# A change to a kernel

A Trainium2 kernel in Tile. Each change is traced through the code before it is run; then its result is given, and at the end why.

## The inputs

From the reference program:

~~~python
D_MODEL = 2048
BATCH = 1
SEQ = 512
DEPTH = 1
ML_HEADS = 8
ML_QK_DIM = D_MODEL // 2 // ML_HEADS
ML_V_DIM = D_MODEL // ML_HEADS
ML_QK_WIDTH = ML_HEADS * ML_QK_DIM
ML_WIDTH = ML_HEADS * ML_V_DIM
GATE_SOFTCAP = 15.0
DN_HEADS = 16
DN_HEAD_DIM = D_MODEL // DN_HEADS
DN_WIDTH = DN_HEADS * DN_HEAD_DIM
CONV_WIDTH = 4
CHUNK = 64
NORM_EPS = 1e-6
IN_SIZES = (ML_QK_WIDTH, ML_QK_WIDTH, ML_WIDTH, ML_WIDTH, ML_WIDTH, ML_HEADS, ML_HEADS,
            3 * DN_WIDTH, DN_WIDTH, DN_HEADS, DN_HEADS,
            D_MODEL, D_MODEL)
IN_DIM = sum(IN_SIZES)
OUT_DIM = ML_WIDTH + DN_WIDTH
kernel_name = "hybrid_mlstm_gdn_gated_merge"
_drawn_inputs = setup_inputs
def setup_inputs(seed: int = 0) -> dict:
    key = jax.random.key(seed)
    ks = jax.random.split(key, 13)
    x = jax.random.normal(ks[0], (BATCH, SEQ, D_MODEL), jnp.float32)
    norm_w = 1.0 + 0.05 * jax.random.normal(ks[1], (DEPTH, D_MODEL), jnp.float32)
    w_in = jax.random.normal(ks[2], (DEPTH, D_MODEL, IN_DIM), jnp.float32) * D_MODEL ** -0.5
    ml_i_bias = 0.1 * jax.random.normal(ks[3], (DEPTH, ML_HEADS), jnp.float32)
    ml_f_bias = 3.0 + 0.5 * jax.random.normal(ks[4], (DEPTH, ML_HEADS), jnp.float32)
    ml_norm_w = 1.0 + 0.05 * jax.random.normal(ks[5], (DEPTH, ML_WIDTH), jnp.float32)
    dn_conv_w = jax.random.normal(ks[6], (DEPTH, CONV_WIDTH, 3 * DN_WIDTH), jnp.float32) * CONV_WIDTH ** -0.5
    dn_a_log = jnp.log(jax.random.uniform(ks[7], (DEPTH, DN_HEADS), jnp.float32, 1.0, 16.0))
    dt = jnp.exp(jax.random.uniform(ks[8], (DEPTH, DN_HEADS), jnp.float32,
                                    math.log(1e-3), math.log(1e-1)))
    dn_dt_bias = dt + jnp.log(-jnp.expm1(-dt))
    dn_norm_w = 1.0 + 0.05 * jax.random.normal(ks[9], (DEPTH, DN_HEAD_DIM), jnp.float32)
    w_out = jax.random.normal(ks[10], (DEPTH, OUT_DIM, D_MODEL), jnp.float32) * OUT_DIM ** -0.5
    final_norm_w = 1.0 + 0.05 * jax.random.normal(ks[11], (D_MODEL,), jnp.float32)
    return {"x": x, "norm_w": norm_w, "w_in": w_in, "ml_i_bias": ml_i_bias,
            "ml_f_bias": ml_f_bias, "ml_norm_w": ml_norm_w, "dn_conv_w": dn_conv_w,
            "dn_a_log": dn_a_log, "dn_dt_bias": dn_dt_bias, "dn_norm_w": dn_norm_w,
            "w_out": w_out, "final_norm_w": final_norm_w}
def setup_inputs(seed=0):
    import zlib
    import numpy as np
    out = dict(_drawn_inputs(seed))
    spreads = {}
    factors = {'ml_i_bias': 64.0, 'ml_norm_w': 8.0, 'dn_norm_w': 4.613}
    for name, (base, spread) in spreads.items():
        noise = np.random.default_rng([zlib.crc32(name.encode()), seed]).standard_normal(out[name].shape)
        drawn = base * np.exp(spread * noise) if base else spread * noise
        out[name] = __import__('jax').numpy.asarray(drawn.astype(out[name].dtype))
    for name, factor in factors.items():
        out[name] = (out[name] * factor).astype(out[name].dtype)
    return out
~~~

## The kernel

This version passes the check below. Parts that the changes do not touch are left out, as marked.

~~~python
from contextlib import ExitStack
import concourse.bass as bass
import concourse.tile as tile
from concourse import mybir
from concourse.masks import make_identity
from concourse._compat import with_exitstack
F32 = mybir.dt.float32
F32R = mybir.dt.float32r
AF = mybir.ActivationFunctionType
ALU = mybir.AluOpType
PSUM = bass.MemoryType.PSUM
DRAM = bass.MemoryType.DRAM
P = 128
S = 512
NC = S // P
D = 2048
KT = D // P
NB = 256
KP = 2
NO = 512
NRAW, NSPL = 4, 4
RAHEAD, SAHEAD = 4, 3
PRIO = 1500
GFIRST = 2
GNARROW = 4
YNARROW = 4
GLAG = 8
HP = S // 2
KH = KT // 2
KLAST = 4
# ... lines 31 to 33 left out
MLH, DNH = 8, 16
ML_Q, ML_K, ML_V, ML_O, ML_Z = 0, 1024, 2048, 4096, 6144
# ... lines 36 to 39 left out
BS = 32
NSYS = 32
UNITS = [(p, p + 1 if 0 < p < 7 else None) for p in range(8)]
SEVEN = ([("z", ML_Z + c, ML_O + c) for c in range(0, D, NO)]
         + [("s", DN_Z + c, DN_Z + c + NO) for c in range(0, D, 2 * NO)]
         + [("v", ML_V + c, ML_V + c + NO) for c in range(0, D, 2 * NO)]
         + [("g", GATE + c, GATE + c + NO) for c in range(GNARROW * NB, 2 * D, 2 * NO)])
# ... lines 47 to 63 left out
):
    nc = tc.nc
    ctx.enter_context(tc.manual_schedule(engines={mybir.EngineType.PE}))
    V, A, G, T = nc.vector, nc.scalar, nc.gpsimd, nc.tensor
    cp = ctx.enter_context(tc.tile_pool(name="cp", bufs=1))
    wp = ctx.enter_context(tc.tile_pool(name="wp", bufs=4))
    dr = ctx.enter_context(tc.tile_pool(name="dr", bufs=1, space=DRAM))
    rows_d = dr.tile([32, S], F32, tag="rows", name="rows_d")
    h_d = dr.tile([KT, 16, BS, 4, BS], F32, tag="hd", name="h_d")
    hm_d = dr.tile([KT, 16, BS, 4, BS], F32, tag="hmd", name="hm_d")
    tg_d = dr.tile([NC, P, 2 * D], F32, tag="tgd", name="tg_d")
# ... lines 75 to 83 left out
    normc = cp.tile([P, 33], F32, tag="normc", name="normc")
    bia = cp.tile([P, 96], F32, tag="bia", name="bia")
    def load_norms(tp, psp):
        nr = tp.tile([16, P], F32, tag="prow", name="nrow")
        nc.sync.dma_start(nr, norm_w.rearrange("(a p) -> a p", p=P))
        pt = psp.tile([P, 16], F32, tag="wk", name="pprm")
        T.transpose(pt, nr, ident[0:16, 0:16])
        V.tensor_copy(normc[:, 0:16], pt)
    def load_params(tp):
# ... lines 93 to 97 left out
        for i in range(2):
            cr = tp.tile([96, P], F32, tag="crow", name=f"crow{i}", bufs=2)
            nc.sync.dma_start(cr, cv[i * 96:(i + 1) * 96, :])
            crs.append(cr)
        o = 0
        for ap, n in ((ml_i_bias, MLH), (ml_f_bias, MLH), (dn_a_log, DNH), (dn_dt_bias, DNH)):
            nc.sync.dma_start(bia[:, o:o + n], ap.partition_broadcast(P))
            o += n
        return crs, nr
    def turn_taps(crs, nr, psp):
        pt = psp.tile([P, 256], F32, tag="wk", name="pprt")
        T.transpose(pt[:, 192:209], nr, ident[0:17, 0:17])
        for i in range(2):
# ... lines 111 to 117 stand in the diff
    def split_lo(lo, src, hi):
        newest["V"] = V.tensor_tensor(out=lo, in0=src, in1=hi.bitcast(F32), op=ALU.subtract).ins
    def behind(eng):
        return tc.issue_after(newest[eng])
    def add_gates(blocks):
        for b in blocks:
            plan.extend(("i", GATE + b * NB, k) for k in range(0, KT, KP))
    plan = [("i", c, k) for c in (ML_Q, ML_K) for k in range(0, KT, KP)]
    add_gates(range(GFIRST))
    nfront = len(plan)
    for p, h in UNITS:
        for kind, c in (("i", DN_K + p * NB), ("m", h), ("i", DN_V + p * NB), ("i", DN_Q + p * NB)):
            if c is not None:
# ... lines 131 to 138 stand in the diff
    def load_raw():
        kind, c, k = plan[len(raws)]
        if kind == "m":
            qk = w_in[k * P:(k + KP) * P, ML_Q:ML_V].rearrange("(k p) (a n) -> p k a n", p=P, a=2)[:, :, :, c * P:(c + 1) * P]
            src, nk, n = None, KP, NB
        elif kind in "in":
            src, nk, n = (w_in if kind == "i" else w_out)[k * P:(k + KP) * P, c:c + NB], KP, NB
        else:
            src, nk, n = w_out[k * P:(k + 1) * P, c:c + NO], 1, NO
        with tc.high_priority(offset=2 * PRIO if len(raws) > RAHEAD else 0):
            raw = wp.tile([P, nk, n], F32, tag="wr", name="wr", bufs=NRAW)
            if src is None:
                for i in range(KP):
                    nc.sync.dma_start(raw[:, i, :].rearrange("p (a n) -> p a n", a=2), qk[:, i])
            else:
                nc.sync.dma_start(raw, src.rearrange("(k p) n -> p k n", p=P))
        raws.append((raw, nk, n))
    def split_next():
        raw, nk, n = raws[len(parts)]
        with tc.high_priority(offset=2 * PRIO if len(parts) > SAHEAD else 0):
            hi = wp.tile([P, nk, n], F32R, tag="wh", name="wh", bufs=NSPL)
            lo = wp.tile([P, nk, n], F32R, tag="wl", name="wl", bufs=NSPL)
# ... lines 161 to 170 left out
    def prepare(i):
        while len(raws) < min(limit[0], i + RAHEAD + 1):
            load_raw()
        while len(parts) < min(limit[0], i + SAHEAD + 1):
            split_next()
    def next_w(kind, c, k):
        i = used[0]
        assert plan[i] == (kind, c, k)
        used[0] += 1
        prepare(i)
        return parts[i]
    def urgent(level=1):
        return tc.high_priority(offset=level * PRIO)
    clock = {"t": 0}
    active = []
    def start(gen, wait=0):
        active.append([gen, clock["t"] + wait])
    def tick():
        clock["t"] += 1
        for r in list(active):
            if r[1] <= clock["t"]:
                try:
                    r[1] = clock["t"] + (next(r[0]) or 2)
                except StopIteration:
                    active.remove(r)
    up = ctx.enter_context(tc.tile_pool(name="up", bufs=1, side="right"))
    uh = up.tile([P, KT, S], F32R, tag="uh", name="uh")
    ul = up.tile([P, KT * S + 120], F32R, tag="ul", name="ul")[:, 0:KT * S].rearrange("p (k s) -> p k s", s=S)
    sas = ExitStack()
    sap = sas.enter_context(tc.tile_pool(name="sap", bufs=1, side="right"))
    suh, sul = (sap.tile([P, KH, 3, HP], F32R, tag=f"su{n}", name=f"su{n}") for n in "hl")
    pss = ctx.enter_context(ExitStack())
    psj = pss.enter_context(tc.tile_pool(name="psj", bufs=3, space=PSUM))
    psw = pss.enter_context(tc.tile_pool(name="psw", bufs=3, space=PSUM))
    pso = pss.enter_context(tc.tile_pool(name="pso", bufs=2, space=PSUM))
    banks = (((psj, "pj"),) * 3 + ((psw, "wk"),), ((psw, "wk"),) * 2 + ((pso, "o"),) * 2)
    def proj_cm(col0, before=None, kind="i"):
        ps = [psj.tile([P, S], F32, tag="pj", name="pj") for _ in range(2)]
# ... lines 209 to 222 left out
    def proj_tm(col0, kind="i"):
        ps = [psj.tile([P, 2, NB], F32, tag="pj", name="pjt") for _ in range(2)]
# ... lines 225 to 240 left out
    p0 = p0s.enter_context(tc.tile_pool(name="p0", bufs=1))
    HD = D // 2
    xts = []
    for c in range(NC):
        xt = p0.tile([P, D], F32, tag=f"x{c}", name=f"xt{c}")
# ... lines 246 to 248 left out
    for _ in range(2):
# ... lines 250 to 265 left out
            newest["V"] = V.tensor_scalar(out=xts[c][:, 0:HD], in0=xts[c][:, 0:HD], scalar1=rs[:, c:c + 1], scalar2=None,
                                        op0=ALU.mult).ins
        newest["A"] = A.mul(xts[c][:, HD:D], xts[c][:, HD:D], rs[:, c:c + 1]).ins
    for c in range(NC):
        xt = xts[c]
        jk = p0.tile([P, HD], F32, tag="jk", name="jk", bufs=2)
        A.activation(jk, xt[:, 0:HD], AF.Square, accum_out=ss[:, c, 0:1])
        jv = p0.tile([P, HD], F32, tag="jv", name="jv", bufs=2)
        sq["V"] = V.scalar_tensor_tensor(out=jv, in0=xt[:, HD:D], scalar=1.0, in1=xt[:, HD:D], op0=ALU.mult, op1=ALU.mult,
                                         accum_out=ss[:, c, 1:2]).ins
        V.tensor_tensor(out=rs[:, c:c + 1], in0=ss[:, c, 0:1], in1=ss[:, c, 1:2], op=ALU.add)
        V.tensor_scalar(out=rs[:, c:c + 1], in0=rs[:, c:c + 1], scalar1=1.0 / D, scalar2=EPS,
                        op0=ALU.mult, op1=ALU.add)
        G.tensor_tensor(out=rs[:, c:c + 1], in0=rs[:, c:c + 1], in1=mhalf[:, c:c + 1], op=ALU.pow)
# ... lines 280 to 283 left out
        pool, tg = ((psw, "wk"), (pso, "o"))[kt % 2]
        pt = pool.tile([P, S], F32, tag=tg, name="put")
# ... lines 286 to 288 left out
        done["V"] = V.scalar_tensor_tensor(out=ul[:, kt, :], in0=pt, scalar=normc[:, kt:kt + 1],
                                           in1=uh[:, kt, :].bitcast(F32), op0=ALU.mult, op1=ALU.subtract).ins
    UA = 2
    for kt in range(UA):
        make_u(kt)
    pgr = psw.tile([P, S], F32, tag="wk", name="pgr")
# ... lines 295 to 316 left out
            t = wp.tile([P, S], F32, tag="tg", name="qk0", bufs=3)
# ... lines 318 to 320 left out
    ps = proj_cm(ML_Q, before=first_block)
    for kt in range(KT - GLAG, KT):
        gate_products(kt)
    gr0 = wp.tile([112, S], F32, tag="tg", name="gr0", bufs=3)
# ... lines 325 to 328 left out
    sbp = sbs.enter_context(tc.tile_pool(name="sbp", bufs=1))
    s4h, s4l = (sbp.tile([P, KH, HP], F32R, tag=f"s4{n}", name=f"s4{n}") for n in "hl")
    X = sbp.tile([P, 2, 2, NO], F32, tag="X", name="X")
    U1, C22 = ([X[:, q, t, :] for t in range(2)] for q in range(2))
    t2_d = dr.tile([2, KH, P, NO], F32, tag="t2d", name="t2_d")
    def u_sums():
        uf, sf = X[:, 0, :, :], X[:, 1, :, :].rearrange("p a (b n) -> p (a b) n", n=HP)
        a11, a21, a12, a22 = uf[:, 0, 0:HP], uf[:, 0, HP:S], uf[:, 1, 0:HP], uf[:, 1, HP:S]
# ... lines 337 to 356 left out
    def gates():
        rows = [sbp.tile([P, 3, S], F32, tag="wr3", name="grow", bufs=3) for _ in range(3)]
        def row(n, i):
            return rows[i // 3][0:n, i % 3, :]
        pgt = psw.tile([P, NC, 112], F32, tag="wk", name="pgt")
        for c in range(NC):
            T.transpose(pgt[:, c, :], gr0[:, c * P:(c + 1) * P], ident[0:112, 0:112])
        sml = sbp.tile([P, 2, NO], F32, tag="t13", name="sml").rearrange("p a n -> p (a n)")[:, 0:240 * NC]
# ... lines 365 to 367 left out
        V.tensor_tensor(out=gt, in0=gt, in1=pgt[:, :, 64:112], op=ALU.add)
        tb = sml[:, 0, :, 0:16]
        A.activation(tb, gt[:, :, 16:32], AF.Tanh, scale=0.5)
        V.tensor_scalar(out=beta, in0=tb, scalar1=0.5, scalar2=0.5, op0=ALU.mult, op1=ALU.add)
        cf = sml[:, 1, :, 0:16]
        V.tensor_tensor(out=cf, in0=gt[:, :, 0:16], in1=bia[:, 0:16].unsqueeze(1).to_broadcast([P, NC, 16]), op=ALU.add)
        A.activation(cf, cf, AF.Tanh, scale=1.0 / CAP)
        y, e, z, z2, sr, sp = (sml[:, i] for i in range(2, 8))
        V.tensor_scalar(out=y[:, :, 0:8], in0=cf[:, :, 8:16], scalar1=-CAP, scalar2=None, op0=ALU.mult)
        V.tensor_tensor(out=y[:, :, 8:24], in0=gt[:, :, 32:48], in1=bia[:, 32:48].unsqueeze(1).to_broadcast([P, NC, 16]), op=ALU.add)
        V.tensor_scalar(out=cf[:, :, 0:8], in0=cf[:, :, 0:8], scalar1=CAP, scalar2=None, op0=ALU.mult)
        V.scalar_tensor_tensor(out=e, in0=y, scalar=-1.0, in1=y, op0=ALU.mult, op1=ALU.max)
        A.activation(e, e, AF.Exp, scale=-1.0)
        V.tensor_scalar(out=z, in0=e, scalar1=2.0, scalar2=None, op0=ALU.add)
        V.reciprocal(z, z)
        V.tensor_tensor(out=z, in0=z, in1=e, op=ALU.mult)
        V.tensor_tensor(out=z2, in0=z, in1=z, op=ALU.mult)
        V.tensor_scalar(out=sr, in0=z2, scalar1=2.0 / 17.0, scalar2=2.0 / 15.0, op0=ALU.mult, op1=ALU.add)
# ... lines 386 to 388 left out
        V.tensor_tensor(out=sr, in0=sr, in1=z, op=ALU.mult)
        V.scalar_tensor_tensor(out=sp, in0=y, scalar=0.0, in1=sr, op0=ALU.max, op1=ALU.add)
        V.tensor_scalar(out=sp[:, :, 0:8], in0=sp[:, :, 0:8], scalar1=-1.0, scalar2=None, op0=ALU.mult)
        ea = sml[:, 8, 0, 0:16]
        A.activation(ea, bia[:, 16:32], AF.Exp)
        V.scalar_tensor_tensor(out=sp[:, :, 8:24], in0=sp[:, :, 8:24], scalar=-1.0,
                               in1=ea.unsqueeze(1).to_broadcast([P, NC, 16]), op0=ALU.mult, op1=ALU.mult)
# ... lines 396 to 399 left out
        for c in range(NC):
            tsl = slice(c * P, (c + 1) * P)
# ... lines 402 to 410 left out
        br, mr, gam = row(MLH, 4), row(MLH, 5), row(DNH, 6)
# ... lines 412 to 415 left out
        iw, ar, nr, er = row(MLH, 7), ir, br, mr
        V.tensor_tensor(out=ar, in0=ir, in1=br, op=ALU.subtract)
        V.tensor_tensor(out=nr, in0=br, in1=mr, op=ALU.subtract)
# ... lines 419 to 421 left out
        A.activation(er, mr, AF.Exp, scale=-1.0)
# ... lines 423 to 425 left out
        pc = psw.tile([P, NC, 32], F32, tag="wk", name="pc")
        for c in range(NC):
            tsl = slice(c * P, (c + 1) * P)
            T.transpose(pc[:, c, 16:32], gam[:, tsl], ident[0:DNH, 0:DNH])
            T.transpose(pc[:, c, 0:8], ar[:, tsl], ident[0:MLH, 0:MLH])
            T.transpose(pc[:, c, 8:16], er[:, tsl], ident[0:MLH, 0:MLH])
        A.activation(negeg, pc[:, :, 16:32], AF.Exp)
        V.tensor_scalar(out=ngam, in0=pc[:, :, 16:32], scalar1=-1.0, scalar2=None, op0=ALU.mult)
# ... lines 434 to 541 stand in the diff
        def sink(c1, c2, m1, m5, m7, last):
            def out_(ps, c, col):
                o = spare(last)
                with urgent(3):
                    A.activation(o, ps, func, scale=scale)
                nc.scalar.dma_start(dst(c, col), o)
            def late(x_, c, col):
                with behind("A"):
                    if func != AF.Copy:
                        A.activation(x_, x_, func, scale=scale)
                    nc.scalar.dma_start(dst(c, col), x_)
                yield 1
            def end5(t):
                add(m5[t], U1[t], m5[t])
                out_(m5[t], t, c2)
                start(late(C22[t], 2 + t, c2), 1)
            def end7(t):
                add(U1[t], U1[t], m7[t])
                start(late(U1[t], 2 + t, c1), 2)
            return (lambda t: out_(m1[t], t, c1)), end5, end7
        return sink
    def sink_z(c1, c2, m1, m5, m7, last):
        col = c1 - ML_Z
# ... lines 565 to 569 left out
        def end5(t):
            add(m5[t], U1[t], m5[t])
            os_[t] = spare(False)
            with urgent(3):
                A.activation(os_[t], m5[t], AF.Tanh, scale=0.5)
            start(late(zs[t], os_[t], t), 5 + 5 * t)
        def late(z, o, c):
# ... lines 577 to 589 left out
        def end7(t):
            add(U1[t], U1[t], m7[t])
            start(late(U1[t], C22[t], 2 + t), 14 + 5 * t)
        return end1, end5, end7
    def sink_s(c1, c2, m1, m5, m7, last):
        def late(z, c, col):
# ... lines 596 to 598 left out
            with behind("V"):
                V.scalar_tensor_tensor(out=z, in0=th, scalar=1.0, in1=z, op0=ALU.add, op1=ALU.mult)
            yield 2
            with behind("A"):
                nc.scalar.dma_start(gz_d[c, :, col - DN_Z:col - DN_Z + NO], z)
        def out_(ps, t, col, wait):
            z = spare(False)
            with urgent(3):
                A.copy(z, ps)
            start(late(z, t, col), wait + 4 * t)
        def end5(t):
            add(m5[t], U1[t], m5[t])
            out_(m5[t], t, c2, 5)
        def end7(t):
            add(U1[t], U1[t], m7[t])
            start(late(U1[t], 2 + t, c1), 12 + 4 * t)
            start(late(C22[t], 2 + t, c2), 14 + 4 * t)
        return (lambda t: out_(m1[t], t, c1, 4)), end5, end7
# ... lines 617 to 629 stand in the diff
            tg = wp.tile([P, 2, NB], F32, tag="tg", name="tgs", bufs=3)
            with urgent():
                A.activation(tg, ps[i], AF.Tanh, scale=0.5)
            nc.sync.dma_start(tg_d[2 * i:2 * i + 2, :, b * NB:(b + 1) * NB].rearrange("c p n -> p c n"), tg)
    start(gates())
    start(u_sums(), 11)
    start(lead(), 38)
    spill(proj_cm(ML_K), 2, 1.0)
    for b in range(GFIRST):
        narrow_gates(b)
    for b, blk in enumerate(SEVEN):
        seven(2 * KH * b, *blk)
    while active:
        tick()
    sbs.close()
    sas.close()
    wks = ExitStack()
    wk = wks.enter_context(tc.tile_pool(name="wkp", bufs=2))
# ... lines 648 to 947 left out
    def ml_head(h, kq, late):
# ... lines 949 to 986 left out
        for c in range(NC):
# ... lines 988 to 992 left out
            if c < NC - 1:
# ... lines 994 to 1002 left out
                c1 = cn
            with urgent():
                A.copy(v1[:, c, :], pn)
            jk = wk.tile([P, NB], F32, tag="jk", name="mjk", bufs=1)
            A.activation(jk, v1[:, c, 0:NB], AF.Square, accum_out=sq[:, c:c + 1])
            if c == NC - 2:
                g = [wk.tile([P, NC, P], F32, tag="g", name="mg", bufs=2) for _ in range(2)]
                for i in range(2):
                    col = h * NB + i * P
# ... lines 1012 to 1017 left out
        V.scalar_tensor_tensor(out=sm, in0=sq, scalar=1.0 / NB, in1=sm, op0=ALU.mult, op1=ALU.add)
        G.tensor_tensor(out=sm, in0=sm, in1=mhalf, op=ALU.pow)
        for i in range(2):
            G.tensor_tensor(out=g[i], in0=g[i], in1=bc(sm, P), op=ALU.mult)
        yield 3
        for i in range(2):
            with behind("V"):
                V.tensor_tensor(out=g[i], in0=v1[:, :, i * P:(i + 1) * P], in1=g[i], op=ALU.mult)
            turn(g[i], hm_d[2 * h + i], True)
            yield 1
    def ml_first(h):
        kq = wk.tile([P, 2, S], F32, tag="mkq", name="mkq", bufs=1)
        for i in range(2):
            nc.sync.dma_start(kq[:, 1 - i, :], qk_d[2 * i + h])
        yield 4
        yield from ml_head(h, kq, 0)
    start(ml_first(0), 1)
    start(ml_first(1), 45)
# ... lines 1036 to 1076 stand in the diff
        tgs = []
        for i in range(2):
            tg = wp.tile([P, 2, NB], F32, tag="tg", name="tgn", bufs=3)
            nc.sync.dma_start(tg, tm(tg_d, i, b * NB))
            tgs.append(tg)
        ps = proj_tm(b * NB, "n")
        for i in range(2):
            with urgent():
                V.scalar_tensor_tensor(out=tgs[i], in0=tgs[i], scalar=1.0, in1=ps[i], op0=ALU.add, op1=ALU.mult)
        for i in range(2):
            xt = wp.tile([P, 2, NB], F32, tag="tg", name="xn", bufs=3)
            nc.sync.dma_start(xt, tm(x.rearrange("(c p) n -> c p n", p=P), i, b * NB))
            with behind("V"):
                V.scalar_tensor_tensor(out=xt, in0=tgs[i], scalar=0.5, in1=xt, op0=ALU.mult, op1=ALU.add)
# ... lines 1091 to 1147 stand in the diff
                        op0=ALU.mult, op1=ALU.add)
# ... lines 1149 to 1157 stand in the diff
        hybrid_body(tc, *args)
_INS = ["x", "norm_w", "w_in", "ml_i_bias", "ml_f_bias", "ml_norm_w", "dn_conv_w",
        "dn_a_log", "dn_dt_bias", "dn_norm_w", "w_out", "final_norm_w"]
def kernel(**inputs):
    import numpy as _np
    import concourse.bacc as _bacc
    from concourse.bass_utils import run_bass_kernel_spmd as _run
    nc = _bacc.Bacc("TRN2", target_bir_lowering=False, num_devices=1)
    arrays, args = {}, []
    for name in _INS:
# ... lines 1168 to 1171 left out
        args.append(nc.dram_tensor(f"in_{name}_dram", a.shape, mybir.dt.from_np(a.dtype), kind="ExternalInput").ap())
    out = nc.dram_tensor("out_0_dram", (S, D), F32, kind="ExternalOutput").ap()
# ... lines 1174 to 1177 left out
~~~

## The check

Each version is built for the chip and then run in the instruction-level simulator with its race detector on. The run must end, and the outputs must be finite and agree with the reference within bounds. A version can fail by a data race, a semaphore race, a deadlock, NaN or inf, wrong values, a read of memory that it has not written, or a refusal by the build. The simulator fills memory that was never written with NaN and refuses most reads of bytes that still belong to an earlier tile. Tile gives a tile its slot at its first write; tiles of one tag take their slots in the order in which the code first writes them, while other ready work may be reordered; a deadlock over slots is found when the kernel is built. The race detector takes semaphore waits and drains, with what follows from them, as order. Queue order serves between TensorE's matmuls and transposes, except in the row-tile case below; on another engine it does not order a compute instruction's write after an earlier compute instruction's read, whatever the distance. It also counts as data races, when nothing orders them, two engines on one PSUM bank and 32-partition quadrant, reads included; two matmuls from different row tiles of one tiling mode into one bank and quadrant; and two Pool instructions in which different Q7 cores both read or both write the same 16 partitions, the cores being counted from each operand's start partition. A wait on an engine's compute instruction covers its earlier compute instructions. Most reads of SBUF or PSUM bytes last written under another tensor's name are refused, padding included.

## Change 1, to the kernel above

~~~diff
--- before.py
+++ after.py
@@ -111,7 +111,7 @@
             T.transpose(pt[:, 96 * i:96 * i + 96], crs[i], ident[0:96, 0:96])
         V.tensor_scalar(out=convc, in0=pt[:, 0:192], scalar1=0.5, scalar2=None, op0=ALU.mult)
         V.tensor_scalar(out=normc[:, 16:32], in0=pt[:, 192:208], scalar1=0.25, scalar2=None, op0=ALU.mult)
-        V.tensor_scalar(out=normc[:, 32:33], in0=pt[:, 208:209], scalar1=0.5, scalar2=None, op0=ALU.mult)
+        V.tensor_scalar(out=normc[:, 32:33], in0=pt[:, 208:209], scalar1=0.25, scalar2=None, op0=ALU.mult)
     newest = {}
     def split_hi(hi, src):
         newest["A"] = A.copy(hi, src).ins
@@ -131,8 +131,7 @@
                 plan += [(kind, c, k) for k in range(0, KT, KP)]
     add_gates(range(GFIRST, GNARROW))
     plan += [("n", b * NB, k) for b in range(YNARROW) for k in range(0, KT, KP)]
-    plan += [("o", nb * NO, br * KT + k) for br in range(2) for nb in range((1 - br) * YNARROW * NB // NO, D // NO)
-             for k in range(KT)]
+    plan += [("o", nb * NO, k) for nb in range(YNARROW * NB // NO, D // NO) for k in range(KT)]
     raws, parts = [], []
     used = [0]
     limit = [nfront]
@@ -434,108 +433,126 @@
         V.tensor_scalar(out=negeg, in0=negeg, scalar1=-1.0, scalar2=None, op0=ALU.mult)
         V.tensor_copy(acol, pc[:, :, 0:8])
         V.tensor_copy(emcol, pc[:, :, 8:16])
-    quads = [(kind, c1, c2, b, g, i) for b, (kind, c1, c2) in enumerate(SEVEN) for g in "AB" for i in range(KH)]
-    rawq, partq = [], {}
-    def load_quad():
-        if len(rawq) == len(quads):
-            return
-        _, c1, c2, b, g, i = quads[len(rawq)]
-        with tc.high_priority(offset=2 * PRIO):
-            r = sbp.tile([P, 3, NO], F32, tag="wr3", name="wr3", bufs=3)
-            k1, k2 = (slice((2 * i + n) * P, (2 * i + n + 1) * P) for n in range(2))
-            if g == "A":
-                src = (w_in[k1, c1:c1 + NO], w_in[k1, c2:c2 + NO], w_in[k2, c2:c2 + NO])
+    def seven_stage(sbp, su, s4, X, t2_d, w_, k0, blocks, sinks, hook, by_half=False):
+        suh, sul = su
+        s4h, s4l = s4
+        U1, C22 = ([X[:, q, t, :] for t in range(2)] for q in range(2))
+        quads = [(kind, c1, c2, b, g, i) for b, (kind, c1, c2) in enumerate(blocks) for g in "AB" for i in range(KH)]
+        rawq, partq = [], {}
+        def load_quad():
+            if len(rawq) == len(quads):
+                return
+            _, c1, c2, b, g, i = quads[len(rawq)]
+            with tc.high_priority(offset=2 * PRIO):
+                r = sbp.tile([P, 3, NO], F32, tag="wr3", name="wr3", bufs=3)
+                k1, k2 = (slice((k0 + 2 * i + n) * P, (k0 + 2 * i + n + 1) * P) for n in range(2))
+                if g == "A":
+                    src = (w_[k1, c1:c1 + NO], w_[k1, c2:c2 + NO], w_[k2, c2:c2 + NO])
+                else:
+                    src = (w_[k2, c1:c1 + NO], w_[k2, c2:c2 + NO], t2_d[b % 2, i])
+                for n in range(3):
+                    nc.sync.dma_start(r[:, n, :], src[n])
+            rawq.append(r)
+        def split(src, wide):
+            if wide:
+                hi, lo = (sbp.tile([P, 2, NO], F32R, tag=f"w2{n}", name=f"w{n}", bufs=2) for n in "hl")
             else:
-                src = (w_in[k2, c1:c1 + NO], w_in[k2, c2:c2 + NO], t2_d[b % 2, i])
-            for n in range(3):
-                nc.sync.dma_start(r[:, n, :], src[n])
-        rawq.append(r)
-    def split(src, wide):
-        if wide:
-            hi, lo = (sbp.tile([P, 2, NO], F32R, tag=f"w2{n}", name=f"w{n}", bufs=2) for n in "hl")
-        else:
-            hi, lo = (wp.tile([P, 1, NO], F32R, tag=f"w{n}", name=f"w{n}", bufs=NSPL) for n in "hl")
-        split_hi(hi, src)
-        split_lo(lo, src, hi)
-        return [(hi[:, n, :], lo[:, n, :]) for n in range(2 if wide else 1)]
-    def prep_sums(q):
-        if q >= len(quads) or q in partq:
-            return
-        _, c1, c2, b, g, i = quads[q]
-        r = rawq[q]
-        with tc.high_priority(offset=2 * PRIO):
-            ts = wp.tile([P, 1, NO], F32, tag="tg", name="ts", bufs=3)
-            if g == "A":
-                t13 = sbp.tile([P, 2, NO], F32, tag="t13", name="t13")
-                V.tensor_tensor(out=t13, in0=r[:, 1:3, :], in1=r[:, 0:2, :], op=ALU.subtract)
-                V.tensor_tensor(out=ts[:, 0, :], in0=r[:, 2, :], in1=t13[:, 0, :], op=ALU.subtract)
-                p_ = split(ts, False)
-                nc.scalar.dma_start(t2_d[b % 2, i], ts[:, 0, :])
-                partq[q] = (p_ + split(r[:, 0:1, :], False), t13)
-            else:
-                V.tensor_tensor(out=ts[:, 0, :], in0=r[:, 0, :], in1=r[:, 2, :], op=ALU.subtract)
-                partq[q] = (split(ts, False), r[:, 0:2, :])
-    def prep_pair(q):
-        if q < len(quads):
-            p_, pair = partq[q]
+                hi, lo = (wp.tile([P, 1, NO], F32R, tag=f"w{n}", name=f"w{n}", bufs=NSPL) for n in "hl")
+            split_hi(hi, src)
+            split_lo(lo, src, hi)
+            return [(hi[:, n, :], lo[:, n, :]) for n in range(2 if wide else 1)]
+        def prep_sums(q):
+            if q >= len(quads) or q in partq:
+                return
+            _, c1, c2, b, g, i = quads[q]
+            r = rawq[q]
             with tc.high_priority(offset=2 * PRIO):
-                w2 = split(pair, True)
-            partq[q] = p_ + w2 if quads[q][4] == "A" else w2 + p_
-    JW, OO = ((psj, "pj"), (psw, "wk")), ((pso, "o"),) * 2
-    def half2(t):
-        return slice(HP + t.start, HP + t.stop)
-    LHS = {"A": (lambda i, t: (suh[:, i, 1, t], sul[:, i, 1, t]),
-                 lambda i, t: (uh[:, 2 * i, t], ul[:, 2 * i, t]),
-                 lambda i, t: (suh[:, i, 0, t], sul[:, i, 0, t]),
-                 lambda i, t: (suh[:, i, 2, t], sul[:, i, 2, t])),
-           "B": (lambda i, t: (uh[:, 2 * i + 1, t], ul[:, 2 * i + 1, t]),
-                 lambda i, t: (s4h[:, i, t], s4l[:, i, t]),
-                 lambda i, t: (uh[:, 2 * i + 1, half2(t)], ul[:, 2 * i + 1, half2(t)]))}
+                ts = wp.tile([P, 1, NO], F32, tag="tg", name="ts", bufs=3)
+                if g == "A":
+                    t13 = sbp.tile([P, 2, NO], F32, tag="t13", name="t13")
+                    V.tensor_tensor(out=t13, in0=r[:, 1:3, :], in1=r[:, 0:2, :], op=ALU.subtract)
+                    V.tensor_tensor(out=ts[:, 0, :], in0=r[:, 2, :], in1=t13[:, 0, :], op=ALU.subtract)
+                    p_ = split(ts, False)
+                    nc.scalar.dma_start(t2_d[b % 2, i], ts[:, 0, :])
+                    partq[q] = (p_ + split(r[:, 0:1, :], False), t13)
+                else:
+                    V.tensor_tensor(out=ts[:, 0, :], in0=r[:, 0, :], in1=r[:, 2, :], op=ALU.subtract)
+                    partq[q] = (split(ts, False), r[:, 0:2, :])
+        def prep_pair(q):
+            if q < len(quads):
+                p_, pair = partq[q]
+                with tc.high_priority(offset=2 * PRIO):
+                    w2 = split(pair, True)
+                partq[q] = p_ + w2 if quads[q][4] == "A" else w2 + p_
+        JW, OO = ((psj, "pj"), (psw, "wk")), ((pso, "o"),) * 2
+        def half2(t):
+            return slice(HP + t.start, HP + t.stop)
+        LHS = {"A": (lambda i, t: (suh[:, i, 1, t], sul[:, i, 1, t]),
+                     lambda i, t: (uh[:, 2 * i, t], ul[:, 2 * i, t]),
+                     lambda i, t: (suh[:, i, 0, t], sul[:, i, 0, t]),
+                     lambda i, t: (suh[:, i, 2, t], sul[:, i, 2, t])),
+               "B": (lambda i, t: (uh[:, 2 * i + 1, t], ul[:, 2 * i + 1, t]),
+                     lambda i, t: (s4h[:, i, t], s4l[:, i, t]),
+                     lambda i, t: (uh[:, 2 * i + 1, half2(t)], ul[:, 2 * i + 1, half2(t)]))}
+        def copy1(t, p1):
+            with urgent(3):
+                A.copy(U1[t], p1)
+        def seven(n0, kind, c1, c2):
+            m6, m1, m5, m7 = ([pool.tile([P, NO], F32, tag=t, name="ps") for pool, t in banks_] for banks_ in (OO, JW, JW, JW))
+            ends = {"A": (lambda t: copy1(t, m6[t]), lambda t: add(U1[t], U1[t], m1[t]),
+                          lambda t: add(C22[t], U1[t], m5[t]), lambda t: add(C22[t], C22[t], m7[t])),
+                    "B": sinks[kind](c1, c2, m1, m5, m7, n0 + 2 * KH == len(quads))}
+            def product(n, m, ts=range(2)):
+                g, i = "AB"[n // KH], n % KH
+                ps = ((m6, m1, m5, m7) if g == "A" else (m1, m5, m7))[m]
+                hi, lo = partq[n0 + n][m]
+                for t in ts:
+                    ah, al = LHS[g][m](i, slice(t * P, (t + 1) * P))
+                    T.matmul(ps[t], ah, hi, start=(g == "A" and i == 0), stop=False, skip_group_check=True)
+                    T.matmul(ps[t], ah, lo, start=False, stop=False, skip_group_check=True)
+                    T.matmul(ps[t], al, hi, start=False, stop=(i == KH - 1), skip_group_check=True)
+                    if i == KH - 1:
+                        ends[g][m](t)
+                tick()
+            N = 2 * KH
+            for n in range(N - 2):
+                hook(n0 + n)
+                prep_sums(n0 + n + 1)
+                prep_pair(n0 + n + 1)
+                load_quad()
+                for m in range(4 if n < KH else 3):
+                    if n == N - 3 and m == 2:
+                        prep_sums(n0 + N - 1)
+                        prep_pair(n0 + N - 1)
+                    product(n, m)
+            load_quad()
+            last = n0 + N == len(quads)
+            for n, m in ((N - 2, 0), (N - 2, 1), (N - 1, 0), (N - 1, 1), (N - 2, 2), (N - 1, 2)):
+                if (n, m) == (N - 2, 1):
+                    prep_sums(n0 + N)
+                if (n, m) == (N - 1, 0):
+                    prep_pair(n0 + N)
+                    load_quad()
+                if last and m == 2 and by_half:
+                    if n == N - 2:
+                        for t in range(2):
+                            product(N - 2, 2, (t,))
+                            product(N - 1, 2, (t,))
+                    continue
+                if last and (n, m) == (N - 1, 1):
+                    hook(len(quads) - 1)
+                product(n, m)
+        def lead():
+            for _ in range(3):
+                load_quad()
+                yield 2
+            prep_sums(0)
+            prep_pair(0)
+            yield 1
+        return lead, seven
     def add(x, a, b):
         with urgent(3):
             V.tensor_tensor(out=x, in0=a, in1=b, op=ALU.add)
-    def copy1(t, p1):
-        with urgent(3):
-            A.copy(U1[t], p1)
-    def seven(n0, kind, c1, c2):
-        m6, m1, m5, m7 = ([pool.tile([P, NO], F32, tag=t, name="ps") for pool, t in banks_] for banks_ in (OO, JW, JW, JW))
-        ends = {"A": (lambda t: copy1(t, m6[t]), lambda t: add(U1[t], U1[t], m1[t]),
-                      lambda t: add(C22[t], U1[t], m5[t]), lambda t: add(C22[t], C22[t], m7[t])),
-                "B": SINK[kind](c1, c2, m1, m5, m7, n0 + 2 * KH == len(quads))}
-        def product(n, m):
-            g, i = "AB"[n // KH], n % KH
-            ps = ((m6, m1, m5, m7) if g == "A" else (m1, m5, m7))[m]
-            hi, lo = partq[n0 + n][m]
-            for t in range(2):
-                ah, al = LHS[g][m](i, slice(t * P, (t + 1) * P))
-                T.matmul(ps[t], ah, hi, start=(g == "A" and i == 0), stop=False, skip_group_check=True)
-                T.matmul(ps[t], ah, lo, start=False, stop=False, skip_group_check=True)
-                T.matmul(ps[t], al, hi, start=False, stop=(i == KH - 1), skip_group_check=True)
-                if i == KH - 1:
-                    ends[g][m](t)
-            tick()
-        N = 2 * KH
-        for n in range(N - 2):
-            prep_sums(n0 + n + 1)
-            prep_pair(n0 + n + 1)
-            load_quad()
-            for m in range(4 if n < KH else 3):
-                if n == N - 3 and m == 2:
-                    prep_sums(n0 + N - 1)
-                    prep_pair(n0 + N - 1)
-                product(n, m)
-        load_quad()
-        last = n0 + N == len(quads)
-        for n, m in ((N - 2, 0), (N - 2, 1), (N - 1, 0), (N - 1, 1), (N - 2, 2), (N - 1, 2)):
-            if (n, m) == (N - 2, 1):
-                prep_sums(n0 + N)
-            if (n, m) == (N - 1, 0):
-                prep_pair(n0 + N)
-                load_quad()
-            if last and (n, m) == (N - 1, 1):
-                limit[0] = len(plan)
-                prepare(nfront - 1)
-            product(n, m)
     def spare(last):
         return wp.tile([P, NO], F32, tag="tg" if last else "wr", name="to", bufs=3 if last else NRAW)
     def sink_flat(dst, func, scale):
@@ -617,13 +634,11 @@
     SINK = {"g": sink_flat(lambda c, col: tg_d[c, :, col - GATE:col - GATE + NO], AF.Tanh, 0.5),
             "v": sink_flat(lambda c, col: v_d[c, :, col - ML_V:col - ML_V + NO], AF.Copy, 1.0),
             "z": sink_z, "s": sink_s}
-    def lead():
-        for _ in range(3):
-            load_quad()
-            yield 2
-        prep_sums(0)
-        prep_pair(0)
-        yield 1
+    def begin_mixers(q):
+        if q == 2 * KH * len(SEVEN) - 1:
+            limit[0] = len(plan)
+            prepare(nfront - 1)
+    lead, seven = seven_stage(sbp, (suh, sul), (s4h, s4l), X, t2_d, w_in, 0, SEVEN, SINK, begin_mixers)
     def narrow_gates(b):
         ps = proj_tm(GATE + b * NB)
         for i in range(2):
@@ -1036,41 +1051,63 @@
     for unit in UNITS:
         dn_unit(*unit)
     hh, hl = {0: uh}, {0: ul}
-    y_d = dr.tile([NC, P, YNARROW * NB], F32, tag="yd", name="y_d")
-    def load_h(base, step):
+    y_d = dr.tile([NC, P, D], F32, tag="yd", name="y_d")
+    def load_tile(dst, src):
+        nc.sync.dma_start(dst.rearrange("p (n t) -> p n t", n=NC), src.rearrange("(n j) r a c -> (j r) n (a c)", n=NC))
+    def split_scaled(hi, lo, src, w):
+        A.activation(hi, src, AF.Copy, scale=w)
+        V.scalar_tensor_tensor(out=lo, in0=src, scalar=w, in1=hi.bitcast(F32), op0=ALU.mult, op1=ALU.subtract)
+    def load_h(src, norm, step, halves):
         for k in range(KT):
             raw = wp.tile([P, S], F32, tag="wr", name="hr", bufs=NRAW)
-            w = normc[:, 32:33] if base else normc[:, 16 + k:17 + k]
-            nc.sync.dma_start(raw.rearrange("p (n t) -> p n t", n=NC),
-                              (h_d if base else hm_d)[k].rearrange("(n j) r a c -> (j r) n (a c)", n=NC))
-            A.activation(hh[base][:, k, :], raw, AF.Copy, scale=w)
-            V.scalar_tensor_tensor(out=hl[base][:, k, :], in0=raw, scalar=w, in1=hh[base][:, k, :].bitcast(F32),
-                                   op0=ALU.mult, op1=ALU.subtract)
+            load_tile(raw, src[k])
+            n = HP if halves and k % 2 == 0 else S
+            split_scaled(uh[:, k, 0:n], ul[:, k, 0:n], raw[:, 0:n], normc[:, norm(k):norm(k) + 1])
             yield step
     for b in range(GFIRST, GNARROW):
         if b == GNARROW - 1:
-            start(load_h(0, 1), 4)
+            start(load_h(hm_d, lambda k: 16 + k, 1, False), 4)
         narrow_gates(b)
-    h1s = ctx.enter_context(ExitStack())
+    h1s, h2s = ctx.enter_context(ExitStack()), ctx.enter_context(ExitStack())
     late = {}
-    def load_x():
-        for c in range(NC):
-            nc.sync.dma_start(late["hf"][:, c, YNARROW * NB:D], x[c * P:(c + 1) * P, YNARROW * NB:D])
-            yield 3
-    def load_y():
-        for c in range(NC):
-            nc.sync.dma_start(late["hf"][:, c, 0:YNARROW * NB], y_d[c])
-            yield 6
+    def h_sums():
+        w = normc[:, 32:33]
+        raws_ = []
+        def load(i):
+            r = late["sb"].tile([P, 3, NO], F32, tag="wr3", name="hs", bufs=3)
+            for n in range(2):
+                load_tile(r[:, n, :], h_d[2 * i + n])
+            raws_.append(r)
+        load(0)
+        load(1)
+        yield 4
+        for i in range(KH):
+            uf = raws_[i]
+            a11, a21, a12, a22 = uf[:, 0, 0:HP], uf[:, 0, HP:S], uf[:, 1, 0:HP], uf[:, 1, HP:S]
+            sf = late["sb"].tile([P, 2, NO], F32, tag="t13", name="hsum").rearrange("p a (b n) -> p (a b) n", n=HP)
+            with behind("V"):
+                V.tensor_tensor(out=sf[:, 0], in0=a21, in1=a22, op=ALU.add)
+                V.tensor_tensor(out=sf[:, 1], in0=sf[:, 0], in1=a11, op=ALU.subtract)
+                V.tensor_tensor(out=sf[:, 2], in0=a11, in1=a21, op=ALU.subtract)
+                V.tensor_tensor(out=sf[:, 3], in0=a12, in1=sf[:, 1], op=ALU.subtract)
+            if i + 2 < KH:
+                load(i + 2)
+            yield 2
+            for (h_, l_), src in ((late["su"], sf[:, 0:3]), (late["s4"], sf[:, 3])):
+                with behind("A"), behind("V"):
+                    split_scaled(h_[:, i], l_[:, i], src, w)
+            yield 2
     def close():
-        if "hf" not in late and not active:
+        if "sb" not in late and not active:
             wks.close()
-            h2p = h1s.enter_context(tc.tile_pool(name="h2p", bufs=1))
-            hh[KT] = h2p.tile([P, KT, S], F32R, tag="hh", name="hh16")
-            hl[KT] = h2p.tile([P, KT * S], F32R, tag="hl", name="hl16").rearrange("p (k s) -> p k s", s=S)
-            late["bp"] = h1s.enter_context(tc.tile_pool(name="bp", bufs=1))
-            late["hf"] = late["bp"].tile([P, NC, D], F32, tag="hf", name="hf")
-            start(load_x(), 2)
-            start(load_h(KT, 3), 14)
+            sb = late["sb"] = h1s.enter_context(tc.tile_pool(name="sb2", bufs=1))
+            late["s4"] = [sb.tile([P, KH, HP], F32R, tag=f"s4{n}", name=f"t4{n}") for n in "hl"]
+            late["X"] = sb.tile([P, 2, 2, NO], F32, tag="X", name="X2")
+            late["ssf"] = sb.tile([P, NC, 3], F32, tag="ssf", name="ssf")
+            late["rf"] = sb.tile([P, NC], F32, tag="rf", name="rf")
+            sa = h2s.enter_context(tc.tile_pool(name="sa2", bufs=1))
+            late["su"] = [sa.tile([P, KH, 3, HP], F32R, tag=f"su{n}", name=f"tu{n}") for n in "hl"]
+            start(h_sums(), 2)
     def tm(d, i, c0):
         return d[2 * i:2 * i + 2, :, c0:c0 + NB].rearrange("c p n -> p c n")
     for b in range(YNARROW):
@@ -1091,57 +1128,133 @@
             with behind("A"):
                 nc.scalar.dma_start(tm(y_d, i, b * NB), xt)
         close()
-    while "hf" not in late:
+    while "sb" not in late:
         tick()
         close()
-    bp, hf = late["bp"], late["hf"]
-    start(load_y(), 4)
-    fw = bp.tile([P, D], F32, tag="fw", name="fw")
-    def load_fw():
+    t2o_d = dr.tile([2, KH, P, NO], F32, tag="t2o", name="t2o_d")
+    X2, ssf = late["X"], late["ssf"]
+    OUTS = [("y", c, c + NO) for c in range(0, D, 2 * NO)]
+    hp = {}
+    def load_hf():
+        hf, fw = hp["hf"], hp["fw"]
+        for c in (2, 3, 0, 1):
+            nc.sync.dma_start(hf[:, c, HD:D], y_d[c, :, HD:D])
+            yield 2
         for i in range(4):
             nc.sync.dma_start(fw[:, i * NO:(i + 1) * NO], final_norm_w[i * NO:(i + 1) * NO].partition_broadcast(P))
-            yield 4
-    start(load_fw(), 70)
-    ssf = bp.tile([P, NC, 4], F32, tag="ssf", name="ssf")
+            yield 1
+        for c in range(NC):
+            nc.sync.dma_start(hf[:, c, 0:HD], y_d[c, :, 0:HD])
+            yield 2
+        for c in range(NC):
+            jk = hp["pool"].tile([P, HD], F32, tag="jk", name="jkf")
+            with behind("A"):
+                A.activation(jk, hf[:, c, 0:HD], AF.Square, accum_out=ssf[:, c, 0:1])
+            G.tensor_tensor(out=hf[:, c, 0:HD], in0=hf[:, c, 0:HD], in1=fw[:, 0:HD], op=ALU.mult)
+            yield 2
+    def open_hf(q):
+        if q == 2 * KH * (len(OUTS) - 1) + KH:
+            h2s.close()
+            hp["pool"] = h2s.enter_context(tc.tile_pool(name="hfp", bufs=1))
+            hp["hf"] = hp["pool"].tile([P, NC, D], F32, tag="hf", name="hf")
+            hp["fw"] = hp["pool"].tile([P, D], F32, tag="fw", name="fw")
+            start(load_hf(), 2)
+    def sink_y(c1, c2, m1, m5, m7, last):
+        tgs = {}
+        U1, C22 = ([X2[:, q, t, :] for t in range(2)] for q in range(2))
+        def load(key, c, col):
+            t = tgs[key] = wp.tile([P, NO], F32, tag="wr", name="ty", bufs=NRAW)
+            nc.sync.dma_start(t, tg_d[c, :, D + col:D + col + NO])
+        def put(key, ps, c, col, now=True):
+            t = tgs[key]
+            with urgent(3) if now else behind("V"):
+                V.scalar_tensor_tensor(out=t, in0=t, scalar=1.0, in1=ps, op0=ALU.add, op1=ALU.mult)
+            if not last:
+                G.dma_start(y_d[c, :, col:col + NO], t, accum_op=ALU.add)
+                return
+            o = hp["hf"][:, c, col:col + NO]
+            with urgent(3) if now else behind("V"):
+                V.tensor_tensor(out=o, in0=o, in1=t, op=ALU.add)
+            A.activation(t, o, AF.Square, accum_out=ssf[:, c, 1 + (col - c1) // NO:2 + (col - c1) // NO])
+        def late_(n, c, col, x_):
+            load(n, c, col)
+            yield 6
+            put(n, x_, c, col, now=False)
+        def half_b():
+            for t in range(2):
+                load((22, t), 2 + t, c2)
+            yield 8
+            for t in range(2):
+                put((22, t), C22[t], 2 + t, c2, now=False)
+                if last:
+                    G.tensor_tensor(out=hp["hf"][:, 2 + t, c2:c2 + NO], in0=hp["hf"][:, 2 + t, c2:c2 + NO],
+                                    in1=hp["fw"][:, c2:c2 + NO], op=ALU.mult)
+                yield 2
+            for t in range(2):
+                load((11, t), t, c1)
+                yield 2
+            for t in range(2):
+                load((12, t), t, c2)
+                yield 2
+            if last:
+                for t in range(2):
+                    w = tgs[21, t] = hp["pool"].tile([P, NO], F32, tag=f"ty{t}", name="ty")
+                    nc.sync.dma_start(w, tg_d[2 + t, :, D + c1:D + c1 + NO])
+                    yield 1
+        def end7(t):
+            add(U1[t], U1[t], m7[t])
+            if last:
+                put((21, t), U1[t], 2 + t, c1)
+            else:
+                start(late_((21, t), 2 + t, c1, U1[t]), 8 + 2 * t)
+        def end5(t):
+            add(m5[t], U1[t], m5[t])
+            put((12, t), m5[t], t, c2)
+        start(half_b(), 4 * KH + 2)
+        return (lambda t: put((11, t), m1[t], t, c1)), end5, end7
+    lead, seven = seven_stage(late["sb"], late["su"], late["s4"], X2, t2o_d, w_out, KT, OUTS, {"y": sink_y}, open_hf, True)
     half_ = 1
-    for br in range(2):
-        base = br * KT
-        for nb in range((1 - br) * YNARROW * NB // NO, D // NO):
-            nsl = slice(nb * NO, (nb + 1) * NO)
-            ps = [pool.tile([P, NO], F32, tag=t, name="py") for pool, t in banks[half_ % 2]]
-            half_ += 1
-            tgs = []
+    for nb in range(YNARROW * NB // NO, D // NO):
+        nsl = slice(nb * NO, (nb + 1) * NO)
+        ps = [pool.tile([P, NO], F32, tag=t, name="py") for pool, t in banks[half_ % 2]]
+        half_ += 1
+        tgs = [X2[:, c // 2, c % 2, :] for c in range(NC)]
+        def load_tg(nsl=nsl, tgs=tgs):
             for c in range(NC):
-                pool, t = (wp, "tg") if half_ % 2 or c == 3 else (bp, "tgb")
-                tg = pool.tile([P, NO], F32, tag=t, name="tgl", bufs=3)
-                nc.sync.dma_start(tg, tg_d[c, :, br * D + nb * NO:br * D + (nb + 1) * NO])
-                tgs.append(tg)
-            def products(kt, c, hi, lo):
+                nc.sync.dma_start(tgs[c], tg_d[c, :, nsl])
+            yield 1
+        def store_y(nsl=nsl, tgs=tgs):
+            for c in range(NC):
+                xt = wp.tile([P, NO], F32, tag="tg", name="xn", bufs=3)
+                nc.sync.dma_start(xt, x[c * P:(c + 1) * P, nsl])
+                yield 4
+                with behind("V"):
+                    V.scalar_tensor_tensor(out=xt, in0=tgs[c], scalar=0.5, in1=xt, op0=ALU.mult, op1=ALU.add)
+                with behind("A"):
+                    nc.scalar.dma_start(y_d[c, :, nsl], xt)
+                yield 1
+        start(load_tg(), 8)
+        if nb == D // NO - 1:
+            start(load_h(h_d, lambda k: 32, 2, True), 4)
+            start(lead(), 2 * KT - 10)
+        for kt in range(KT):
+            hi, lo = next_w("o", nb * NO, kt)
+            for c in range(NC):
                 tsl = slice(c * P, (c + 1) * P)
-                T.matmul(ps[c], hh[base][:, kt, tsl], hi[:, 0, :], start=(kt == 0), stop=False)
-                T.matmul(ps[c], hh[base][:, kt, tsl], lo[:, 0, :], start=False, stop=False)
-                T.matmul(ps[c], hl[base][:, kt, tsl], hi[:, 0, :], start=False, stop=(kt == KT - 1))
+                T.matmul(ps[c], uh[:, kt, tsl], hi[:, 0, :], start=(kt == 0), stop=False)
+                T.matmul(ps[c], uh[:, kt, tsl], lo[:, 0, :], start=False, stop=False)
+                T.matmul(ps[c], ul[:, kt, tsl], hi[:, 0, :], start=False, stop=(kt == KT - 1))
                 if c % 2:
                     tick()
-            last = KLAST if nb == D // NO - 1 and br == 1 else 0
-            for kt in range(KT - last):
-                w = next_w("o", nb * NO, base + kt)
-                for c in range(NC):
-                    products(kt, c, *w)
-            ws = [next_w("o", nb * NO, base + kt) for kt in range(KT - last, KT)]
-            for c in range(NC):
-                for i, w in enumerate(ws):
-                    products(KT - last + i, c, *w)
-            for c in range(NC):
-                tg = tgs[c]
-                V.scalar_tensor_tensor(out=tg, in0=tg, scalar=1.0, in1=ps[c], op0=ALU.add, op1=ALU.mult)
-                V.scalar_tensor_tensor(out=hf[:, c, nsl], in0=tg, scalar=0.5, in1=hf[:, c, nsl],
-                                       op0=ALU.mult, op1=ALU.add)
-                if br == 1:
-                    A.activation(ps[c], hf[:, c, nsl], AF.Square, accum_out=ssf[:, c, nb:nb + 1])
-                    if nb < D // NO - 1:
-                        G.tensor_tensor(out=hf[:, c, nsl], in0=hf[:, c, nsl], in1=fw[:, nsl], op=ALU.mult)
-    rf = bp.tile([P, NC], F32, tag="rf", name="rf")
+        for c in range(NC):
+            with urgent():
+                V.scalar_tensor_tensor(out=tgs[c], in0=tgs[c], scalar=1.0, in1=ps[c], op0=ALU.add, op1=ALU.mult)
+        start(store_y(), 1)
+    for b, blk in enumerate(OUTS):
+        seven(2 * KH * b, *blk)
+    while active:
+        tick()
+    hf, fw, rf = hp["hf"], hp["fw"], late["rf"]
     for c in range(NC):
         V.reduce_sum(out=rf[:, c:c + 1], in_=ssf[:, c, :], axis=mybir.AxisListType.X)
         V.tensor_scalar(out=rf[:, c:c + 1], in0=rf[:, c:c + 1], scalar1=1.0 / D, scalar2=EPS,
@@ -1149,9 +1262,11 @@
         G.tensor_tensor(out=rf[:, c:c + 1], in0=rf[:, c:c + 1], in1=mhalf[:, 0:1], op=ALU.pow)
         A.mul(hf[:, c, 0:HD], hf[:, c, 0:HD], rf[:, c:c + 1])
         nc.sync.dma_start(out[c * P:(c + 1) * P, 0:HD], hf[:, c, 0:HD])
-        V.tensor_scalar(out=hf[:, c, HD:D - NO], in0=hf[:, c, HD:D - NO], scalar1=rf[:, c:c + 1], scalar2=None, op0=ALU.mult)
-        V.scalar_tensor_tensor(out=hf[:, c, D - NO:D], in0=hf[:, c, D - NO:D], scalar=rf[:, c:c + 1], in1=fw[:, D - NO:D],
+        n = D if c < 2 else D - NO
+        V.scalar_tensor_tensor(out=hf[:, c, HD:n], in0=hf[:, c, HD:n], scalar=rf[:, c:c + 1], in1=fw[:, HD:n],
                                op0=ALU.mult, op1=ALU.mult)
+        if c > 1:
+            V.tensor_scalar(out=hf[:, c, n:D], in0=hf[:, c, n:D], scalar1=rf[:, c:c + 1], scalar2=None, op0=ALU.mult)
         nc.sync.dma_start(out[c * P:(c + 1) * P, HD:D], hf[:, c, HD:D])
 def hybrid_block(tc, *args):
     with tc.block(schedule_with_timeline_sim=True):
~~~

### Trace

1. Hunks in diff order.
- `normc[:, 32:33]` goes from 0.5 to 0.25.
- `plan` keeps only branch 0 "o" entries, nb 2 and 3.
- The seven-product code becomes `seven_stage(...)`, with `hook` and `by_half`.
- `lead, seven` come from that function for the first use, with `begin_mixers`.
- `y_d` widens to `[NC, P, D]`. `load_h` refills `uh`/`ul`; `h_sums`, pools `sb2` and `sa2`, and tags `wr3`, `t13`, `s4`, `su`, `X` are new.
- The output stage gets `load_hf`, `open_hf`, `sink_y`, pool `hfp` (hf, fw, jk, ty0, ty1), `load_tg` and `store_y` in `X2`.
- The tail uses `fw` on `HD:n`.

2. Is 0.25 right? Before, branch 1 took 0.5 from `normc` and `scalar=0.5` in the merge. `put` multiplies by `(t + 1)` alone, so 0.25 restores the product.

3. Is the algebra the same? Group A takes r = (b11, b12, b22): `t13` = (b12-b11, b22-b12), `ts` = b22-b12+b11. `h_sums` writes sf = (a21+a22, that minus a11, a11-a21, a12 minus the second). `LHS` pairs su 1 with `ts`, a11 with b11, su 0 and su 2 with `t13`; B adds a12·b21, s4·b22 and a22·(b21-T2). These are the seven Winograd products, with U1, C22, m1, m5 and m7 combined consistently. `load_h(..., True)` fills only half of each even k, and `LHS` reads only that half.

4. Does `load_h(h_d)` overwrite `uh` too soon? The nb=3 loop ticks twice per kt. The generator writes index k at tick 4+2k, when kt = k+1 has been emitted, so the reads of k precede it in the code and Tile orders the write after them. k=15 comes at tick 34, inside `seven`, long before B at i=7 reads it.

5. Space. `sb2`: s4 16 KiB, X 8, wr3 18, t13 4, w2 16, total 62 KiB plus two small tiles. `sa2`: 48 KiB. The removed set was 64 + 32 + 8 + 6 = 110 KiB plus two small tiles, so the sum is equal. `hfp`: 32 + 8 + 4 + 2 + 2 = 48 KiB, exactly what `h2s.close()` frees. Since `h2s` was entered after `h1s`, stack order holds.

6. `X2` in the narrow "o" loop. `tgs = [X2[:, c // 2, c % 2, :] ...]` names the same four buffers for nb=2 and nb=3. Let T be the clock after the nb=2 products.
- `start(store_y(), 1)`: c=0 loads x at T+1, then `yield 4`, and merges at T+5. `yield 1` brings c=1 to T+6, merging at T+10; c=2 merges at T+15, c=3 at T+20.
- nb=3 begins with no tick in between. `start(load_tg(), 8)` runs at T+8 and loads all four buffers with nb=3 gate values.

Do the nb=2 values for c=1..3 survive until T+10? They do not. The DMA into `tgs[1]` is emitted at T+8, the read by `in0=tgs[c]` at T+10. Tile keeps the emission order, so the merge takes tanh gate values in place of gated products. Three of four row blocks of columns 1024 to 1535 come out finite and wrong.

7. Ticks of one `seven` in the output stage, t0 being its start. A makes 8·4 = 32 products, ticks 1 to 32; n=8..13 make 18, to 50; then (14,0) is 51, (14,1) 52, (15,0) 53, (15,1) 54. `half_b` starts at `4 * KH + 2` = 34: it loads (22,t) at 34, puts C22 at 42 and 44, and loads (11,0), (11,1), (12,0), (12,1) at 46, 48, 50, 52. `end1` during product 53 finds (11,t); `end5` during product 54 finds (12,t). In the last block (21,0) loads at 54 and (21,1) at 55, while `by_half` fires `end7` in products 56 and 58. No key is missing.

8. `open_hf` and the new `fw`. `q == 2 * KH * (len(OUTS) - 1) + KH` is 24, met at n=8 of block 1, clock t0+32, so `start(load_hf(), 2)` gives t0+34. `hf` halves `HD:D` load at 34 (c=2), 36 (c=3), 38 and 40. Then `fw` pieces i=0..3 are loaded at 42, 43, 44, 45.

What reads `fw` first? In `half_b`, after `put((22, t), ...)`, the `if last` branch multiplies by `hp["fw"][:, c2:c2 + NO]`, with c2 = 1536. For t=0 that is emitted at t0+42, for t=1 at t0+44. Piece i=3, the only writer of 1536:2048, comes at t0+45. Moreover `half_b` stands before `load_hf` in `active`, so at tick 42 no byte of `fw` has been written at all.

9. Could scheduling rescue that? Tile takes dependencies from the emission order, so the later DMA becomes a write after the read and cannot be moved before it. `fw` lies in space released by `sa2`, whose bytes were last written under another name, or else never written. The GpSimd multiply of `hf[:, 2, 1536:2048]` therefore reads bytes no `fw` write has supplied. This is certain on every schedule.

10. Remaining places. `hf` for c=2 and 3 is loaded at 34 and 36, before the puts. Block 0's `late_` ends by about tick 16 of block 1, so its accumulations precede the `y_d[c, :, 0:HD]` loads from tick 46 on in emission order. The accumulating DMA is issued from GpSimd, as the Trainium skill's DMA page requires. The GpSimd compute operands are all SBUF. At the tail, c<2 multiplies `fw` over HD:D, and c>1 only to D-NO, agreeing with the early multiply.

11. Weighing. Two faults are certain: the gate overwrite in `X2` (finite wrong values, seen only at the comparison) and the read of `fw` before its first write. The second stops the run at the read itself, before outputs are compared. The forecast is a refused read of unwritten or foreign bytes; a build refusal or NaN is the nearest alternative, with wrong values behind it.

Verdict before the run: it reads memory that it has not written, or goes out of bounds (chance of passing: 3 in 100).

### Result

The version read memory that it had not written, or went out of bounds.

~~~text
RuntimeError: Attempt to read data for sbuf tensor fw_21485 (id: 3758) accessed memory that's potentially conflicting with
  - tul_19128 (line 1109, id: 3366)
~~~

## Why change 1 failed

Another version passed the same check. Against the failing version:

~~~diff
--- before.py
+++ after.py
@@ -1137,12 +1137,12 @@
     hp = {}
     def load_hf():
         hf, fw = hp["hf"], hp["fw"]
+        for i in range(4):
+            nc.sync.dma_start(fw[:, i * NO:(i + 1) * NO], final_norm_w[i * NO:(i + 1) * NO].partition_broadcast(P))
+            yield 1
         for c in (2, 3, 0, 1):
             nc.sync.dma_start(hf[:, c, HD:D], y_d[c, :, HD:D])
             yield 2
-        for i in range(4):
-            nc.sync.dma_start(fw[:, i * NO:(i + 1) * NO], final_norm_w[i * NO:(i + 1) * NO].partition_broadcast(P))
-            yield 1
         for c in range(NC):
             nc.sync.dma_start(hf[:, c, 0:HD], y_d[c, :, 0:HD])
             yield 2
@@ -1183,24 +1183,24 @@
         def half_b():
             for t in range(2):
                 load((22, t), 2 + t, c2)
-            yield 8
+            for t in range(2):
+                load((11, t), t, c1)
+            yield 2
+            if last:
+                for t in range(2):
+                    w = tgs[21, t] = hp["pool"].tile([P, NO], F32, tag=f"ty{t}", name="ty")
+                    nc.sync.dma_start(w, tg_d[2 + t, :, D + c1:D + c1 + NO])
+            yield 9 if last else 5
             for t in range(2):
                 put((22, t), C22[t], 2 + t, c2, now=False)
                 if last:
                     G.tensor_tensor(out=hp["hf"][:, 2 + t, c2:c2 + NO], in0=hp["hf"][:, 2 + t, c2:c2 + NO],
                                     in1=hp["fw"][:, c2:c2 + NO], op=ALU.mult)
-                yield 2
-            for t in range(2):
-                load((11, t), t, c1)
-                yield 2
+                yield 1
+            yield 2 if last else 5
             for t in range(2):
                 load((12, t), t, c2)
-                yield 2
-            if last:
-                for t in range(2):
-                    w = tgs[21, t] = hp["pool"].tile([P, NO], F32, tag=f"ty{t}", name="ty")
-                    nc.sync.dma_start(w, tg_d[2 + t, :, D + c1:D + c1 + NO])
-                    yield 1
+                yield 1
         def end7(t):
             add(U1[t], U1[t], m7[t])
             if last:
@@ -1233,7 +1233,7 @@
                 with behind("A"):
                     nc.scalar.dma_start(y_d[c, :, nsl], xt)
                 yield 1
-        start(load_tg(), 8)
+        start(load_tg(), 24)
         if nb == D // NO - 1:
             start(load_h(h_d, lambda k: 32, 2, True), 4)
             start(lead(), 2 * KT - 10)
~~~

In block 1 of the output stage, with t0 the clock at its start, `half_b` first runs at t0 + 34 (`4 * KH + 2`). It resumes after `yield 8` at 42. There, and again at 44, the `if last` branch has GpSimd multiply by `hp["fw"][:, c2:c2 + NO]`, columns 1536:2048.

`load_hf`, started by the hook at clock t0 + 32, also first runs at 34. It spends 34, 36, 38 and 40 on `hf`, then emits the four `fw` pieces at 42, 43, 44 and 45. The piece for 1536:2048 is the last, so both multiplies precede its only writer.

`h2s.close()` had released `su`, and `fw` took that space; hence the message's `tul`. The message does not name the reader, but the printed code has no other read of `fw` this early.

Hunk 1 cures it: the pieces go out at 34 to 37. Hunk 2 moves the multiplies to 45 and 46; alone it would fail, since at 45 `half_b` still runs before `load_hf`.

The rule, that most reads of bytes last written under another name are refused, is the check's. A chip would be harmed (not run): the code makes output rows of c = 2 and 3, columns 1536:2048, take what is left in `fw`'s space, by the message low parts of split sums in `tul`, as norm weights.

The trace in hindsight. Step 8 decided it: multiplies at t0+42 and t0+44 against the last `fw` piece at t0+45, with `half_b` earlier in `active`. The message settles what step 9 left open, "last written under another name, or else never written": the former, `tul`.

Step 6's second fault stands on the code: `store_y` merges at T+5, 10, 15 and 20, while `load_tg` refills all four `X2` buffers at T+8. Its values were never compared, because the refused read stopped the run. The passing version lacks it: hunk 3's wait of 24 falls after 20 and inside the 32 ticks of the nb=3 loop.

To carry over. Where tick-driven generators share a tile, list the clock of each emitted read and of the write to that exact slice, and break ties by their position in `active`. Do this above all for a tile placed in a just-released pool.
